# A change to a kernel

A Trainium2 kernel in Tile. Each change is traced through the code before it is run; then its result is given, and at the end why.

## The inputs

From the reference program:

~~~python
D_MODEL = 1024
BATCH = 1
SEQ = 512
DEPTH = 1
GRID_W = 64
CTX_LEN = 256
H_RET = 4
RET_DK = 128
RET_DV = 128
RET_W = H_RET * RET_DV
H_GDN = 4
GDN_DK = 128
GDN_DV = 128
GDN_W = H_GDN * GDN_DV
SHORT_CONV = 3
CHUNK = 128
ROPE_BASE = 10000.0
N_STATE = 2 * RET_W + 2 * GDN_W + 4 * H_GDN
N_QUERY = 2 * RET_W + 2 * GDN_W + 2 * D_MODEL
N_IN = N_STATE + N_QUERY
N_EXPERTS = 64
TOP_K = 8
N_GROUPS = 8
TOPK_GROUPS = 4
D_EXPERT = 256
D_SHARED = 256
ROUTED_SCALE = 2.5
EXPERT_BLOCK = 128
EPS = 1e-6
D_MIX = D_MODEL
CONV_CH = D_MIX // 2
CONV_WIDTH = 31
N_HEADS = 8
HEAD_DIM = (D_MIX - CONV_CH) // N_HEADS
ATTN_W = N_HEADS * HEAD_DIM
NA_ROWS = 8
NA_COLS = 16
QB_W = 16
KB_W = 32
N_EXPERTS_2 = 16
D_EXPERT_2 = 2048
EC_FACTOR = 2
N_MOD = 6
NEG_INF = -1e30
W_IN_COLS = 2 * CONV_CH + 3 * ATTN_W
_drawn_inputs = setup_inputs
def setup_inputs(seed=0):
    out = dict(first_inputs(seed))
    for name, value in second_inputs(seed + 1).items():
        if name != "x":
            out[name + "_2"] = value
    return out
def setup_inputs(seed=0):
    import zlib
    import numpy as np
    out = dict(_drawn_inputs(seed))
    spreads = {}
    factors = {'norm_mix_post': 3.65,
     'norm_ffn_post': 5.486,
     'ret_gn_w': 4.362,
     'gdn_norm_w': 4.1,
     'ctx_2': 3.268,
     'b_mod_2': 4.5,
     'norm_mix_g_2': 8.0,
     'conv_b_2': 8.0,
     'conv_ln_g_2': 8.0,
     'conv_ln_b_2': 8.0,
     'rpb_2': 8.0,
     'norm_ffn_g_2': 8.0}
    for name, (base, spread) in spreads.items():
        noise = np.random.default_rng([zlib.crc32(name.encode()), seed]).standard_normal(out[name].shape)
        drawn = base * np.exp(spread * noise) if base else spread * noise
        out[name] = jnp.asarray(drawn.astype(out[name].dtype))
    for name, factor in factors.items():
        out[name] = (out[name] * factor).astype(out[name].dtype)
    return out
~~~

## The kernel

This version passes the check below. Parts that the changes do not touch are left out, as marked.

~~~python
import itertools
from contextlib import ExitStack
from types import SimpleNamespace
import numpy as np
import concourse.bass as bass
import concourse.tile as tile
from concourse import mybir
from concourse._compat import with_exitstack
F32 = mybir.dt.float32
F32R = mybir.dt.float32r
BF = mybir.dt.bfloat16
I32 = mybir.dt.int32
U32 = mybir.dt.uint32
AF = mybir.ActivationFunctionType
OP = mybir.AluOpType
AX = mybir.AxisListType
PSUM = bass.MemoryType.PSUM
DRAM = bass.MemoryType.DRAM
P = 128
D = 1024
ND = 8
NX = 512
NC_ = 256
# ... lines 24 to 27 left out
NE, FE, CAP, XB = 64, 256, 128, 96
FIRST = 4
FALLING = ((1, 192), (3, 128), (4, 104), (4, 96), (4, 88), (4, 80), (4, 76), (8, 72), (8, 64), (8, 56), (8, 48), (4, 40))
ROOM = [CAP] * FIRST + [c for n, c in FALLING for _ in range(n)]
BLOCKS = [(r, lo, min(c - lo, CAP)) for r, c in enumerate(ROOM) for lo in range(0, c, CAP)]
C_ID, C_UI, C_LI, C_US, C_LS, C_ONE, C_IOTA = range(7)
N_SQ = 7
O_POS = N_SQ * 128
O_NM = O_POS + 8
O_LS8 = O_NM + 4 * 32
O_TOK = O_LS8 + 64
O_ROOM = O_TOK + 4
O_END = O_ROOM + 64
O_COS, O_SIN, O_DF, O_DB = 0, 4 * 64, 4 * 64 + 4 * 128, 4 * 64 + 5 * 128
def make_consts():
    p = np.arange(128)[:, None]
    f = np.arange(128)[None, :]
    sq = np.zeros((N_SQ, 128, 128), np.float32)
    sq[C_ID] = p == f
    sq[C_UI] = p <= f
    sq[C_LI] = p >= f
    sq[C_US] = p < f
    sq[C_LS] = p > f
    sq[C_ONE] = 1.0
    sq[C_IOTA] = f + 0 * p
    tok = np.arange(NX)
    inv = (10000.0 ** (-np.arange(32, dtype=np.float32) / np.float32(32))).astype(np.float32)
    ang = np.concatenate([(tok // 64).astype(np.float32)[:, None] * inv,
                          (tok % 64).astype(np.float32)[:, None] * inv], axis=-1)
    cos = np.cos(ang).astype(np.float32).reshape(4, 128, 64).transpose(1, 0, 2).reshape(128, 256)
    sin = np.sin(ang).astype(np.float32)
    sin = np.concatenate([-sin, sin], axis=-1).reshape(4, 128, 128).transpose(1, 0, 2).reshape(128, 512)
    i = np.arange(128, dtype=np.float32)
    pos = np.zeros((128, 8), np.float32)
    pos[:, 0] = 127 - i
    pos[:, 1] = i
    pos[:, 2] = i + 1
    pos[:, 3] = 128 - i
    pos[:, 4] = 128.0
    pos[:, 5] = i
    pos[:, 6] = [NE - e + (FIRST - e) * 2 ** 17 if e < FIRST else NE - e for e in range(128)]
    room = np.broadcast_to(np.array(ROOM, np.float32), (128, NE))
    nm = np.zeros((128, 4, 32), np.float32)
    for n in range(4):
        b0 = min(max(16 * n - 8, 0), 32)
        for q in range(128):
            gp, r, c8 = q // 64, (q // 8) % 8, q % 8
            qc = 16 * n + 8 * gp + c8
            c0 = min(max(qc - 8, 0), 48)
            for w in range(32):
                kc = b0 + w
                nm[q, n, w] = 0.0 if c0 <= kc < c0 + 16 else -1e30
    ls8 = np.broadcast_to(np.tril(np.ones((8, 8), np.float32), -1).reshape(1, 64), (128, 64))
    tok = i[:, None] + 128.0 * np.arange(4, dtype=np.float32)[None]
    kept = np.concatenate([sq.transpose(1, 0, 2).reshape(128, N_SQ * 128), pos, nm.reshape(128, 128), ls8, tok, room], axis=1)
    first = np.concatenate([cos, sin, np.maximum(f - p, 0), np.maximum(p - f, 0)], axis=1)
    return kept.astype(np.float32), first.astype(np.float32)
R_C, R_CC, R_GMIX, R_GFFN, R_CONV, R_RGN, R_GGN = 0, 8, 16, 24, 32, 68, 72
R_C2, R_CC2, R_GMIX2, R_GFFN2, R_CB2, R_LNG, R_LNB = 76, 84, 92, 100, 108, 112, 116
NE2, FE2, CAP2 = 16, 2048, 64
BIG = float(1 << 20)
NW = 4
# ... lines 90 to 95 stand in the diff
        self.nc = tc.nc
        self.cp = ctx.enter_context(tc.tile_pool(name="cp", bufs=1))
        self.wp = ctx.enter_context(tc.tile_pool(name="wp", bufs=NW))
        self.up = ctx.enter_context(tc.tile_pool(name="up", bufs=1))
        self.pp = ctx.enter_context(tc.tile_pool(name="pp", bufs=8, space=PSUM))
        self.dp = ctx.enter_context(tc.tile_pool(name="dp", bufs=1, space=DRAM))
        self.uid = 0
        self.chains = []
    def nm(self, s):
        self.uid += 1
        return f"{s}_{self.uid}"
    @staticmethod
    def shaped(v, shape):
        if len(shape) == 2:
            return v.rearrange("p (a b) -> p a b", a=shape[0])
        if len(shape) == 3:
            return v.rearrange("p (a b c) -> p a b c", a=shape[0], b=shape[1])
        if len(shape) == 4:
            return v.rearrange("p (a b c d) -> p a b c d", a=shape[0], b=shape[1], c=shape[2])
        return v
    def ps(self, *shape):
        t = self.pp.tile([P, 512], F32, tag="b", name=self.nm("ps"))
        if not shape:
            return t
        return self.shaped(t[:, :int(np.prod(shape))], shape)
    def u(self, *shape, dt=F32, parts=P, name="u"):
        n = int(np.prod(shape))
        words = (n + 1) // 2 if dt == BF else n
        for tag, size, bufs in CLASSES:
            if words <= size:
                break
        else:
            raise ValueError(shape)
        t = self.up.tile([P, size * (2 if dt == BF else 1)], dt, tag=tag, bufs=bufs, name=self.nm(name))
        return self.shaped(t[:parts, :n], shape)
    def wload(self, src):
        t = self.wp.tile([P, 2048], F32, tag="w", name=self.nm("w"))
        n = int(np.prod(src.shape[1:]))
        v = self.shaped(t[:, :n], tuple(src.shape[1:]))
        self.nc.sync.dma_start(v, src)
        return v
    def wrows(self, name, r0, n):
        return self.wload(self.a[name][r0:r0 + n * P].rearrange("(k p) f -> p k f", p=P))
    def wcols(self, name, c0, n):
        return self.wload(self.a[name][:, c0:c0 + n].rearrange("(k p) f -> p k f", p=P))
    def dump(self, name, ap, *idx):
        if name in self.dbg:
            d = self.dbg[name]
            self.nc.sync.dma_start(d[idx] if idx else d, ap)
    def rsqrt(self, x, n, name="rs"):
        nc = self.nc
        y, si, t = self.u(n, name=name), self.u(n, dt=I32, name="rqi"), self.u(n, name="rqu")
        nc.vector.tensor_scalar(si, x.bitcast(I32), 1, None, op0=OP.logical_shift_right)
        nc.vector.tensor_scalar(y.bitcast(I32), si, -1.0, float(0x5F3759DF), op0=OP.mult, op1=OP.add)
        nc.vector.tensor_mul(t, y, y)
        nc.vector.scalar_tensor_tensor(t, t, -0.5, x, op0=OP.mult, op1=OP.mult)
        nc.vector.scalar_tensor_tensor(y, t, 1.5, y, op0=OP.add, op1=OP.mult)
# ... lines 153 to 168 left out
    def acc_mm(self, ps, pairs):
        n = len(pairs)
        for i, (l, r) in enumerate(pairs):
            self.nc.tensor.matmul(ps, l, r, start=(i == 0), stop=(i == n - 1))
    def transposes(self, ps, srcs, parts=P):
        for i, s in enumerate(srcs):
            self.nc.tensor.transpose(ps[:, i], s, self.ident[:parts, :parts])
    def start(self, *gens):
        self.chains += gens
# ... lines 178 to 184 left out
    def dense(self, ps, pairs, every=2):
# ... lines 186 to 197 left out
    def setup(self):
# ... lines 199 to 206 left out
        self.pos = self.cst[:, O_POS:O_NM]
# ... lines 208 to 229 left out
        brow, ps = self.u(512, name="brow"), self.ps()
# ... lines 231 to 274 left out
    def normed_T(self, tiles, A, B, name, perm=False):
        return self.feat_T(self.normed(tiles), A, B, name, perm)
    def normed(self, tiles):
# ... lines 278 to 280 left out
        for t, x in enumerate(tiles):
            y = self.u(D, name="xs")
            nc.vector.tensor_scalar(y, x, rs[:, t:t + 1], None, op0=OP.mult)
            xs.append(y)
# ... lines 285 to 297 left out
    def feat_T(self, xs, A, B, name, perm=False):
# ... lines 299 to 301 left out
        for k in range(ND):
# ... lines 303 to 311 left out
            views.append(big[:, k % per])
# ... lines 313 to 327 left out
        for i, _ in enumerate(self.mod_part("w_mod", 0, cm, mcol, 0, 3)):
# ... lines 329 to 374 left out
        tiles = [(2048, "a")]
# ... lines 376 to 390 left out
    def w_split(self, n, wait):
        for _ in range(wait):
            yield
        if n < len(self.w_groups) and n not in self.w_ready:
# ... lines 395 to 397 left out
            for h in (range(2) if j == 2 else (0,)):
                src = w[:, 4 * h:4 * h + 4] if j == 2 else w[:, :, j * P:(j + 1) * P]
                res.append(self.split(src, (4, 256) if j == 2 else (ND, P), self.nc.gpsimd, "ws"))
# ... lines 401 to 404 left out
        for _ in self.w_split(n, 0):
# ... lines 406 to 411 left out
        ps = self.ps()[:, :n]
# ... lines 413 to 415 left out
        ps = self.ps()[:, :n]
        self.dense(ps, self.three([(w[0][:, k], w[1][:, k]) for k in range(ND)], x), 6 if n == NX else 12)
        return ps
    def gates_ab(self):
        nc = self.nc
        w = self.w_next()[0]
        sb = self.u(NT, parts=16, name="abT")
# ... lines 423 to 434 left out
        be, la, g, gl, eg, egl, et, neg = [new(n) for n in ("be", "la", "g", "gl", "eg", "egl", "et", "neg")]
# ... lines 436 to 438 left out
        nc.vector.tensor_scalar(be, be, 1.0, None, op0=OP.add)
# ... lines 440 to 468 left out
    def gdn_feats(self, g):
# ... lines 470 to 474 left out
        for j in range(2):
            w = self.w_next()[0]
            px, pc = self.feat3(w, self.hx, NX), self.feat3(w, self.hc, NC_)
            self.start(self.gdn_k(g, j, px, pc))
        g.Vx, g.Vc = self.u(2, 4, P, name="gV"), self.u(2, 2, P, name="gV")
        g.Vt = lambda h, n: g.Vx[:, h, n] if n < 4 else g.Vc[:, h, n - 4]
        for j in range(2):
            w = self.w_next()[0]
            px, pc = self.feat3(w, self.hx, NX), self.feat3(w, self.hc, NC_)
            self.start(self.gdn_v(g, j, px, pc))
        for j in range(2):
            self.start(self.gdn_q(g, j, self.feat3(self.w_next()[0], self.hx, NX)))
    def conv_silu(self, parts, ct):
# ... lines 488 to 490 left out
        for ps, n in parts:
# ... lines 492 to 495 left out
            ts.append(t)
        yield
        ths = []
        for t, (_, n) in zip(ts, parts):
            th = self.u(n, name="cvh")
            nc.scalar.activation(th, t, AF.Tanh, scale=0.5)
            ths.append(th)
# ... lines 503 to 508 left out
    def to_rows(self, ts, dsts, scale=1.0):
        pts = []
        for t, d in zip(ts, dsts):
# ... lines 512 to 514 left out
            pts.append(pt)
# ... lines 516 to 518 left out
    def unit_rows(self, dsts, scale):
# ... lines 520 to 522 left out
        for d in dsts:
            cols.append(c)
# ... lines 525 to 539 left out
    def to_cols(self, srcs, dsts):
        pts = []
        for s in srcs:
            pt = self.ps(s.shape[1], P)
            self.transposes(pt, [s[:, i] for i in range(s.shape[1])])
            pts.append(pt)
# ... lines 546 to 549 left out
    def gdn_k(self, g, j, px, pc):
        ts = yield from self.conv_silu([(px, NX), (pc, NC_)], 4 + 2 * g.p + j)
# ... lines 552 to 559 left out
    def gdn_v(self, g, j, px, pc):
        ts = yield from self.conv_silu([(px, NX), (pc, NC_)], 8 + 2 * g.p + j)
        yield from self.to_rows(ts, [g.Vx[:, j], g.Vc[:, j]], 0.5)
        g.v += 1
    def gdn_q(self, g, j, px):
        nc = self.nc
        ts = yield from self.conv_silu([(px, NX)], 2 * g.p + j)
# ... lines 567 to 589 left out
    def gdn_decay(self, g, h):
# ... lines 591 to 597 left out
        for ns in groups:
# ... lines 599 to 601 left out
            pks.append(pk)
        yield
        for pk, ns in zip(pks, groups):
            k = self.u(len(ns), P, name="KK")
            nc.scalar.copy(k, pk)
            KK.append(k)
        for dirn, lm_c, rhs_c, gr in ((0, C_LS, C_UI, groups), (1, C_LI, C_US, groups), (1, C_US, C_LI, groups[:1])):
# ... lines 609 to 615 left out
            for ns in gr:
# ... lines 617 to 619 left out
                pss.append(ps)
            yield
            es = []
            for ps, ns in zip(pss, gr):
                e = self.u(len(ns), P, name="E")
                nc.scalar.activation(e, ps, AF.Exp)
                es.append(e)
# ... lines 627 to 638 left out
    def gdn_chain(self, g):
# ... lines 640 to 646 left out
        for h in range(2):
            for n in range(4):
                self.dump("gdn_o", o[:, 4 * h + n], 2 * g.p + h, slice(n * P, n * P + P))
# ... lines 650 to 658 left out
    def gdn_scan(self, g):
# ... lines 660 to 671 left out
        for step in range(6):
# ... lines 673 to 688 left out
            for i, (d, h) in enumerate(ch):
                n = n_(d)
                R = g.Rx[d][:, 4 * h + n] if n < 4 else g.Rc[d][:, 2 * h + n - 4]
# ... lines 692 to 734 left out
    def out_gate(self, g):
        nc = self.nc
        gz = self.u(2, NX, name="gz")
        for j in range(2):
# ... lines 739 to 741 left out
            g.z.append(gz[:, j])
# ... lines 743 to 756 left out
        ps = self.feat3(self.w_next()[0], self.hx, NX)
        t = self.u(NX, name="gsp")
        nc.scalar.activation(t, ps, AF.Tanh, scale=0.5)
        nc.gpsimd.dma_start(self.gsp[2 * dt_ + br], t)
    def gdn_inverse(self, g):
        nc, Lx, Lc = self.nc, g.Lx, g.Lc
        q = lambda i: slice(32 * i, 32 * i + 32)
# ... lines 764 to 773 left out
        for _ in range(3):
# ... lines 775 to 790 left out
        def part(Ls, nI, d, b0, out):
            L = Ls[d]
            bs = slice(b0, b0 + nI)
            R, X = self.u(nI, P, name="R"), self.u(nI, 64, name="X")
            nc.gpsimd.memset(R, 0.0)
            nc.gpsimd.memset(X, 0.0)
# ... lines 797 to 799 left out
            if d == 0:
                nc.gpsimd.tensor_copy(X[q(0), :, 0:32], Tc[q(0), bs])
                nc.gpsimd.tensor_copy(X[q(1), :, 32:64], Tc[q(1), bs])
            else:
                nc.gpsimd.tensor_copy(X[q(2), :, 0:32], Uc[q(2), bs])
                nc.gpsimd.tensor_copy(X[q(3), :, 32:64], Uc[q(3), bs])
# ... lines 806 to 829 left out
            if d == 0:
                for m in range(2):
                    neg(R[q(2 * m), :, q(2 * m + 1)], p2[q(2 * m)])
                neg(X[q(1), :, 0:32], p2[q(1)])
            else:
                for m in range(2):
                    neg(R[q(2 * m + 1), :, q(2 * m)], p2[q(2 * m + 1)])
                neg(X[q(2), :, 32:64], p2[q(2)])
            yield
            p3 = self.ps(nI, 64)
            for i in range(nI):
                rhs = X[0:64, i] if d == 0 else R[0:64, i, 0:64]
# ... lines 842 to 848 left out
            for i in range(nI):
# ... lines 850 to 852 left out
                else:
                    nc.tensor.matmul(p4[64:128, i], X[64:128, i], Pd[64:128, i], start=True, stop=True,
# ... lines 855 to 861 left out
        parts = [part(Ls, nI, d, b0 + nI * d, out) for Ls, nI, b0, out in ((Lc, 4, 16, g.Rc), (Lx, 8, 0, g.Rx))
                 for d in range(2)]
        live = []
        while parts or live:
            if parts:
                live.append(parts.pop(0))
            live = [x for x in live if next(x, self) is not self]
            yield
    def ret_consts(self):
# ... lines 871 to 888 left out
        for d in range(2):
            s = slice(4 * d, 4 * d + 4)
            for i, pc in enumerate((d, 2 + d, 4)):
                nc.scalar.activation(self.rw[:, i, s], self.lg[:, s], AF.Exp, scale=self.pos[:, pc:pc + 1])
# ... lines 893 to 902 left out
    def ret_feats(self, r):
# ... lines 904 to 909 left out
        for what, ts in (("k", 6), ("v", 6), ("q", 4)):
            w = self.w_next()
            for t in range(ts):
                x, o = (self.hx, t) if t < 4 else (self.hc, t - 4)
                ps = self.ps()[:, :256]
                o = slice(o * P, o * P + P)
                self.dense(ps, self.three([[v[:, o] for v in x[k]] for k in range(ND)],
                                          [[v[:, k % 4] for v in w[k // 4]] for k in range(ND)]), 12)
                if what == "v" or t >= 4:
                    X, C = (r.Vx, r.Vc) if what == "v" else (r.Kx, r.Kc)
                    nc.scalar.copy(X[:, :, t] if t < 4 else C[:, :, t - 4], ps.rearrange("p (h e) -> p h e", h=2))
                else:
                    self.rope(ps, t, (r.Kx if what == "k" else r.Qx)[:, :, t])
    def ret_chain(self, r):
# ... lines 924 to 929 left out
        for h in range(2):
# ... lines 931 to 936 left out
            for i in range(0, 5, 2):
                ns = [[order[d][j] for j in range(i, min(i + 2, 5))] for d in range(2)]
                vws = []
                for d in range(2):
                    for n in ns[d]:
                        vw = self.u(P, name="vw")
                        nc.vector.tensor_scalar(vw, r.Vt(h, n), self.rw[:, 0, 4 * d + hh:][:, :1], None, op0=OP.mult)
                        vws.append(vw)
# ... lines 945 to 981 left out
            for n in range(4):
                self.dump("ret_o", oh[:, n], hh, slice(n * P, n * P + P))
# ... lines 984 to 993 left out
        for i in range(8):
            nc.vector.tensor_scalar(o[:, i], o[:, i], mv[:, i, 0:1], rs[:, i:i + 1], op0=OP.subtract, op1=OP.mult)
        yield
        yield from self.gated(r, o, 0, 0)
    def mix_out(self):
        nc = self.nc
        mT, parts = [self.u(2, NX, name="mT") for _ in range(4)], []
        raw = [[self.wrows(n, 256 * i, 2) for i in range(2)] for n in ("w_gdn_out", "w_ret_out")]
        for br in (1, 0):
# ... lines 1003 to 1011 left out
            for dt_ in range(8):
# ... lines 1013 to 1018 left out
                else:
# ... lines 1020 to 1024 left out
                    if dt_ % 2:
                        hi, lo = self.split(mT[dt_ // 2], (2, NX), name="mp")
                        parts += [(hi[:, j], lo[:, j]) for j in range(2)]
        return parts
    def mix_rows(self):
        nc, mcol = self.nc, self.mcol
        gb = self.load_bcast("norm_mix_post")
        G = self.bcast_row(mcol[:, 16:24, 0], "G1")
        self.tick()
        nc.gpsimd.tensor_scalar(gb, gb, 0.5, None, op0=OP.mult)
        nc.gpsimd.tensor_mul(G, G, gb)
        A = self.mod_cols(self.col[:, R_GFFN:R_GFFN + 8], mcol, 4, 0, "f1")
        rows = [G]
        for cols, n in ((A, "Ar"), (mcol[:, 24:32, 0], "Br")):
            rows.append(self.bcast_row(cols, n))
            self.tick()
        return rows
    def square_split(self, raw, hf, wait):
        if hf == 0:
            self.wsq = [[], []]
        for w in raw:
            for _ in range(wait):
                yield
            hi, lo = self.split(w[:, :, hf * 512:hf * 512 + 512], (2, 512), self.nc.gpsimd, "wq")
            self.wsq[hf] += [(hi[:, j], lo[:, j]) for j in range(2)]
    def square_mm(self, x, raw, step):
        for hf in range(2):
            while len(self.wsq[hf]) < ND:
                self.tick()
            if hf == 0:
                self.start(self.square_split(raw, 1, 2))
            for t in range(4):
                ps = self.ps()
                self.dense(ps, self.three([[v[:, t * P:(t + 1) * P] for v in x[k]] for k in range(ND)], self.wsq[hf]), 6)
                step(t, hf, ps)
    def phase_b(self):
        nc, a, cp, mcol, mT = self.nc, self.a, self.cp, self.mcol, self.mT
        self.h2d = self.dp.tile([NX, D], F32, name="h2d")
        self.acc = self.dp.tile([NX, D], F32, name="acc")
        self.x1 = [self.u(D, name="xr") for _ in range(4)]
        for t in range(4):
            nc.scalar.dma_start(self.x1[t], a["x"][t * P:(t + 1) * P])
        G, Ar, Br = self.rows1
        self.route_setup()
        hT, mixed = [None] * 4, [[self.u(2, name="ss")] for _ in range(4)]
        def step(t, hf, ps):
            m = self.u(512, name="mx")
            nc.scalar.activation(self.u(512, name="junk2"), ps, AF.Square, scale=0.5, accum_out=mixed[t][0][:, hf:hf + 1])
            nc.vector.tensor_mul(m, ps, G[:, hf * 512:hf * 512 + 512])
            mixed[t].append(m)
            if hf:
                hT[t] = self.u(ND, P, name="h2T")
                self.start(self.to_experts(t, mixed[t], Ar, Br, hT[t]))
        self.square_mm(mT, self.wo, step)
        self.xg = [self.u(D, name="xg") for _ in range(4)]
        for t in self.xg:
            nc.gpsimd.memset(t, 0.0)
        wsh = self.wcols("w_sh_gate", 0, 256), self.wcols("w_sh_up", 0, 256), self.wrows("w_sh_down", 0, 2)
        raw = {e: self.expert_loads(e, e) for e in range(EARLY)}
        st = {}
# ... lines 1085 to 1096 stand in the diff
                self.slots(FIRST if b < FIRST else b + 4)
            while nxt < min(n, b + 4) and nxt in self.table:
                st[nxt] = self.ex_gather(nxt)
                nxt += 1
            while nl < min(n, b + 1 + AHEAD):
                r, lo, _ = BLOCKS[nl]
                if lo == 0:
                    raw[r] = self.expert_loads(r if r < FIRST else self.expert_at(nl - FIRST), r)
                nl += 1
            if b == 0:
                ws[0] = self.expert_split(raw.pop(0))
            if b < n:
                cur = ws[BLOCKS[b][0]]
                st[b]["wd"] = cur[2]
                if b + 1 < n and BLOCKS[b + 1][1] == 0:
                    r = BLOCKS[b + 1][0]
                    ws[r] = self.expert_split(raw.pop(r))
                self.ex_gu(st[b], cur[0], 0)
            if b > 0:
                self.ex_hT(st[b - 1])
            if b < n:
                self.ex_gu(st[b], cur[1], 1)
            if b + 1 < n:
                self.ex_T(st[b + 1])
# ... lines 1121 to 1126 stand in the diff
                gb = self.load_bcast("norm_ffn_post")
                G = self.bcast_row(mcol[:, 40:48, 0], "G2")
                nc.gpsimd.tensor_mul(G, G, gb)
        wkv = [self.wcols("w_in_2", 1536 + 256 * i, 256) for i in range(2)]
        self.overflow()
        wkv += [self.wcols("w_in_2", 1536 + 256 * i, 256) for i in (2, 3)]
        ys = [self.u(D, name="moe") for _ in range(4)]
        for t in range(4):
            nc.sync.dma_start(ys[t], self.acc[t * P:(t + 1) * P])
            self.dump("moe1", ys[t], slice(t * P, t * P + P))
        self.x2 = self.x1
        self.hp = []
        self.start(self.to_mixer(ys, G))
        self.kv_done = False
        self.w_stream("w_in_2", [(c + 256 * i + P * j, "a") for i in range(2) for j in range(2) for c in (512, 0)] +
                      [(c + 256 * i, m) for i in range(2) for c, m in ((1024, "c"), (1536, "c"), (2048, "r"))], 3)
        for i in range(3):
            self.w_fetch(i)
        self.ctx2_kv(wkv)
        for n in range(2):
            for _ in self.w_split(n, 0):
                pass
        self.kv_done = True
        self.drain()
    def to_mixer(self, ys, G):
        nc, mcol = self.nc, self.mcol2
        st = []
        for p in range(2):
            ss = self.u(2, name="ss")
            for i in range(2):
                nc.scalar.activation(self.u(D, name="junk"), ys[2 * p + i], AF.Square, accum_out=ss[:, i:i + 1])
            st.append(ss)
        for p in range(2):
            nc.vector.tensor_scalar(st[p], st[p], 1.0 / D, EPS, op0=OP.mult, op1=OP.add)
            rs, ss = self.rsqrt(st[p], 2), self.u(2, name="ss")
            for i in range(2):
                y, x = ys[2 * p + i], self.x2[2 * p + i]
                nc.vector.scalar_tensor_tensor(y, y, rs[:, i:i + 1], G, op0=OP.mult, op1=OP.mult)
                (nc.vector if i else nc.gpsimd).tensor_add(x, x, y)
                self.dump("x2", x, slice((2 * p + i) * P, (2 * p + i) * P + P))
                nc.scalar.activation(self.u(D, name="junk"), x, AF.Square, accum_out=ss[:, i:i + 1])
            st[p] = ss
            yield
        for p in range(2):
            nc.vector.tensor_scalar(st[p], st[p], 1.0 / D, EPS, op0=OP.mult, op1=OP.add)
            rs = self.rsqrt(st[p], 2)
            for i in range(2):
                t = 2 * p + i
                if i:
                    nc.scalar.activation(ys[t], self.x2[t], AF.Copy, scale=rs[:, i:i + 1])
                else:
                    nc.vector.tensor_scalar(ys[t], self.x2[t], rs[:, i:i + 1], None, op0=OP.mult)
            yield
        while not self.kv_done:
            yield
        B, self.hp = mcol[:, 0:8, 0], []
        for k in range(ND):
# ... lines 1184 to 1192 left out
            self.hp.append((hi[:, k % 2], lo[:, k % 2]))
    def to_experts(self, t, mixed, Ar, Br, hT):
# ... lines 1195 to 1201 left out
        for hf in range(2):
            h = slice(hf * 512, hf * 512 + 512)
# ... lines 1204 to 1213 left out
        self.dump("h2", mix, slice(t * P, t * P + P))
# ... lines 1215 to 1225 left out
        ps = self.ps()
        lg = ps[:, :NE]
        self.acc_mm(lg, [(hT[:, k], self.wr[:, k]) for k in range(ND)])
        yield
        yield from self.route(t, lg)
    def rows_T(self, tiles, bigs, name, wait):
# ... lines 1232 to 1241 left out
        for _ in range(wait):
            yield
        for k in range(ND):
            if k % per == 0:
                bigs.append(self.u(per, n * P, name=name))
# ... lines 1247 to 1250 left out
    def route_setup(self):
# ... lines 1252 to 1262 left out
        nc.vector.tensor_copy(self.sconst[:, :, 0], self.pos[:, 5:6].to_broadcast([P, 4]))
# ... lines 1264 to 1269 left out
        self.room = self.u(NE, parts=NE, name="room")
        nc.scalar.dma_start(self.room, a["consts"][:NE, O_ROOM:])
        self.ready = self.routed = 0
        self.sorted, self.table = False, {}
    def route(self, t, lg):
# ... lines 1275 to 1296 left out
        nc.vector.tensor_reduce(keep, gt, axis=AX.X, op=OP.add)
        nc.vector.tensor_scalar(keep, keep, 4.0, None, op0=OP.is_lt)
# ... lines 1299 to 1305 left out
        nc.vector.tensor_scalar(self.selb[:, t], sel, -2e30, None, op0=OP.is_lt)
        nc.vector.tensor_scalar(sel, sel, -2e30, None, op0=OP.is_lt)
        yield
        pp = self.ps()
        self.acc_mm(pp[:, :NE], [(self.mk[:, 1], self.selb[:, i]) for i in range(t)] + [(self.mk[:, 0], self.selb[:, t])])
        wts, ws = self.wts[:, t], self.u(1, name="ws")
        nc.vector.tensor_mul(wts, sc, sel)
        nc.vector.tensor_reduce(ws, wts, axis=AX.X, op=OP.add)
# ... lines 1314 to 1328 left out
    def slot_mm(self, ps, G, aux):
        self.acc_mm(ps[:, 0:3], [(G[:, t], self.sconst[:, t]) for t in range(4)])
        self.acc_mm(ps[:, 3:6], [(G[:, t], aux[:, t]) for t in range(4)])
# ... lines 1332 to 1343 left out
        for _ in self.slots_steps(b0):
            pass
    def slots_steps(self, b0):
# ... lines 1347 to 1350 left out
        ps = self.shaped(bank[:, :6 * n], (n, 6))
        for i in range(n):
            G.append(self.u(4, P, dt=BF, name="G"))
# ... lines 1354 to 1388 left out
    def expert_loads(self, e, r):
        a, e = self.a, slice(e, e + 1) if isinstance(e, int) else bass.ds(e, 1)
# ... lines 1391 to 1395 left out
    def ex_gather(self, b, table=None):
# ... lines 1397 to 1399 left out
        self.nc.gpsimd.indirect_dma_start(out=xg, out_offset=None, in_=self.h2d,
                                          in_offset=bass.IndirectOffsetOnAxis(ap=idx, axis=0),
# ... lines 1402 to 1405 left out
        for raw, eng in zip(w, lo):
            hi, low = self.split(raw, (4, FE), eng, name="we")
            out += [(hi[:, k], low[:, k]) for k in range(4)]
        return out
    def ex_T(self, s):
        nc, c = self.nc, s["c"]
        s["xT"] = []
        for h in range(2):
            pt = self.ps(4, c)
            self.transposes(pt, [s["xg"][:, (4 * h + k) * P:(4 * h + k + 1) * P] for k in range(4)], c)
            hi, lo = self.split(pt, (4, c), name="xT")
            s["xT"] += [(hi[:, k], lo[:, k]) for k in range(4)]
    def ex_gu(self, s, w, i):
        nc, c = self.nc, s["c"]
        if i == 0:
            s["ps"] = self.ps(2, FE)[:c]
        self.dense(s["ps"][:, i], self.three(s["xT"], w), ND)
        if i == 1:
            h = s["h"] = self.u(FE, name="eh")[:c]
            nc.scalar.activation(h, s["ps"][:, 0], AF.Silu)
            nc.vector.tensor_mul(h, h, s["ps"][:, 1])
    def ex_hT(self, s):
        nc, c = self.nc, s["c"]
        pt = self.ps(2, c)
        self.transposes(pt, [s["h"][:, k * P:(k + 1) * P] for k in range(2)], c)
        s["hT"] = self.u(2, c, name="ehT")
        nc.vector.tensor_copy(s["hT"], pt)
    def ex_down(self, s):
        nc, c = self.nc, s["c"]
        y = self.u(D, name="ey")[:c]
        for hf in range(2):
            ps = self.ps()[:c]
            self.acc_mm(ps, [(s["hT"][:, k], s["wd"][k][:, hf * 512:(hf + 1) * 512]) for k in range(2)])
            if hf == 0:
                nc.scalar.activation(y[:, 0:512], ps, AF.Copy, scale=s["sw"])
            else:
                nc.vector.tensor_scalar(y[:, 512:], ps, s["sw"], None, op0=OP.mult)
        nc.gpsimd.indirect_dma_start(out=self.acc, out_offset=bass.IndirectOffsetOnAxis(ap=s["idx"], axis=0),
                                     in_=y, in_offset=None, bounds_check=NX - 1, oob_is_err=False, compute_op=OP.add)
    def shared(self, hT, wg, wu, wd):
        nc = self.nc
        hs = self.u(2, NX, name="hsh")
        for t in range(4):
            for _ in range(16):
                if self.ready <= t:
                    self.tick()
            for j in range(2):
                ps = self.ps(2, P)
                for i, w in enumerate((wg, wu)):
                    self.dense(ps[:, i], [(w[:, k, j * P:(j + 1) * P], hT[t][:, k]) for k in range(ND)], 8)
                h = hs[:, j, t * P:(t + 1) * P]
                nc.scalar.activation(h, ps[:, 0], AF.Silu)
                nc.vector.tensor_mul(h, h, ps[:, 1])
        for t in range(4):
            y = self.u(D, name="ysh")
            for hf in range(2):
                ps = self.ps()
# ... lines 1463 to 1470 stand in the diff
        key, place = self.u(1, parts=NE, name="okey"), self.u(1, parts=NE, name="oplace")
        keys, R = self.u(NE, parts=NE, name="okeys"), self.u(FIRST + NE, parts=NE, name="orank")
        nc.gpsimd.memset(R, 0.0)
        nc.scalar.copy(self.cnt, pc[:NE, 0:1])
        nc.vector.scalar_tensor_tensor(key, pc[:NE, 0:1], float(2 * NE), self.pos[:NE, 6:7], op0=OP.mult, op1=OP.add)
        nc.vector.tensor_copy(keys, pc[:NE, NE:2 * NE])
        yield
        pT, wT = self.u(NX, parts=NE, name="pmT"), self.u(NX, parts=NE, name="wT")
        kr = self.ps()
        nc.tensor.transpose(kr[:NE, 0:NE], self.pos[:NE, 6:7].to_broadcast([NE, NE]), self.ident[:NE, :NE])
        nc.vector.scalar_tensor_tensor(keys, keys, float(2 * NE), kr[:NE, 0:NE], op0=OP.mult, op1=OP.add)
        nc.vector.tensor_scalar(keys, keys, key, None, op0=OP.is_gt)
        nc.vector.tensor_reduce(place, keys, axis=AX.X, op=OP.add)
        nc.vector.tensor_scalar(R[:, 1:NE + 1], self.sq(C_IOTA)[:NE, 0:NE], place, None, op0=OP.is_equal)
        room = self.u(1, parts=NE, name="oroom")
        nc.vector.tensor_mul(keys, R[:, 1:NE + 1], self.room)
        nc.vector.tensor_reduce(room, keys, axis=AX.X, op=OP.add)
        nc.vector.tensor_copy(R[:, FIRST:FIRST + 1], R[:, FIRST + 1:FIRST + 2])
        for src, dst in ((self.pm, pT), (self.wts, wT)):
            pt = self.ps()
            for t in range(4):
                nc.tensor.transpose(pt[:NE, t * P:(t + 1) * P], src[:, t], self.ident)
            nc.scalar.copy(dst, pt[:NE])
            yield
        nb = len(BLOCKS) - FIRST
        Rs = R[:, FIRST:NE + 1]
        four = self.u(NE // 4, parts=NE, name="four")
        Rp = R[:, FIRST:].rearrange("p (g i) -> p g i", i=4)
        nc.vector.scalar_tensor_tensor(four, Rp[:, :, 3], float(NE), Rp[:, :, 2], op0=OP.mult, op1=OP.add)
        for i in (1, 0):
            nc.vector.scalar_tensor_tensor(four, four, float(NE), Rp[:, :, i], op0=OP.mult, op1=OP.add)
        nc.tensor.matmul(kr[0:1, NE:NE + NE // 4], self.pos[:NE, 5:6], four, start=True, stop=True)
        self.order = self.u(NE // 4, parts=1, dt=I32, name="order")
        nc.vector.tensor_copy(self.order, kr[0:1, NE:NE + NE // 4])
        ps = self.ps(2, 4, nb)
        for i, src in enumerate((pT, wT)):
            for t in range(4):
                nc.tensor.matmul(ps[:, i, t], src[:, t * P:(t + 1) * P], Rs, start=True, stop=True)
        self.pms, self.auxs = self.u(4, nb, name="pms"), self.u(4, nb, 3, dt=BF, name="auxs")
        w = self.u(4, nb, name="wsr")
        nc.scalar.copy(self.pms, ps[:, 0])
        nc.vector.tensor_copy(w, ps[:, 1])
# ... lines 1513 to 1520 stand in the diff
        for b in range(4):
            nc.vector.tensor_tensor(ge[:, b:b + 1], self.cnt, los[:, b:b + 1], op=OP.is_gt)
        nc.vector.tensor_reduce(ex, ge, axis=AX.X, op=OP.add)
        yield
        pe = self.ps()
        nc.tensor.matmul(pe[:NE, 0:1], self.sq(C_US)[:NE, :NE], ex, start=True, stop=True)
        nc.tensor.matmul(pe[0:1, 1:2], ex, self.ones[:NE, 0:1], start=True, stop=True)
        yield
        nc.vector.tensor_copy(exb, pe[:NE, 0:1])
        self.nX = self.cp.tile([1, 1], I32, name="nX")
        nc.vector.tensor_copy(self.nX, pe[0:1, 1:2])
        iox = self.sq(C_IOTA)[:NE, 0:XB]
        M = self.u(4, XB, parts=NE, name="ovM")
        vs = []
        for b in range(4):
            t = self.u(1, parts=NE, name="ovt")
            nc.vector.tensor_scalar(t, exb, float(b), None, op0=OP.add)
            nc.vector.tensor_scalar(M[:, b], iox, t, ge[:, b:b + 1], op0=OP.is_equal, op1=OP.mult)
            m, m2 = self.u(NX, parts=NE, name="ovm"), self.u(NX, parts=NE, name="ovm2")
            nc.vector.tensor_scalar(m, pT, los[:, b:b + 1], None, op0=OP.is_ge)
            nc.vector.tensor_scalar(m2, pT, los[:, b + 1:b + 2], None, op0=OP.is_lt)
            nc.vector.tensor_mul(m, m, m2)
            nc.vector.tensor_scalar(m2, pT, los[:, b:b + 1], 1.0, op0=OP.subtract, op1=OP.add)
            nc.vector.tensor_mul(m2, m2, m)
            nc.vector.tensor_mul(m, m, wT)
            vs.append((m2, m))
            yield
        px, pw = self.ps(4, XB), self.ps(4, XB)
        for t in range(4):
            self.acc_mm(px[:, t], [(vs[b][0][:, t * P:(t + 1) * P], M[:, b]) for b in range(4)])
            self.acc_mm(pw[:, t], [(vs[b][1][:, t * P:(t + 1) * P], M[:, b]) for b in range(4)])
        yield
        xk = self.u(XB, 8, name="xk")
        nc.vector.tensor_scalar(xk[:, :, 0:4].rearrange("p x t -> p t x"), px, -1.0, None, op0=OP.add)
        nc.vector.tensor_copy(xk[:, :, 4:8].rearrange("p x t -> p t x"), pw)
        nc.tensor.matmul(pe[0:1, 32:32 + 4 * XB], self.pos[:NE, 5:6], M.rearrange("p b x -> p (b x)"), start=True, stop=True)
        yield
        ef, ei = self.u(XB, parts=1, name="eidf"), self.u(XB, dt=I32, parts=1, name="eid")
        pe4 = pe[0:1, 32:32 + 4 * XB].rearrange("p (b x) -> p x b", b=4)
        nc.vector.tensor_reduce(ef, pe4, axis=AX.X, op=OP.add)
        nc.vector.tensor_copy(ei, ef)
        self.xkd = self.dp.tile([XB, P, 8], F32, name="xkd")
        self.xed = self.dp.tile([XB, 1], I32, name="eidd")
        nc.scalar.dma_start(self.xkd.rearrange("x p t -> p x t"), xk)
        nc.scalar.dma_start(self.xed.rearrange("x o -> o x"), ei)
    def over_slots(self, k8):
        nc = self.nc
        aux, r = self.u(4, 1, 3, dt=BF, name="oaux"), self.u(4, 1, name="ores")
        self.w_parts(aux, k8[:, 4:8].rearrange("p (t o) -> p t o", o=1), r)
        G = self.u(4, P, dt=BF, name="G")
        nc.vector.tensor_tensor(G, self.iota4, k8[:, 0:4, None].to_broadcast([P, 4, P]), op=OP.is_equal)
        ps = self.ps(1, 6)
        self.slot_mm(ps[:, 0], G, aux[:, :, 0])
        return self.slot_cols(ps, 1)
    def overflow(self):
        nc, tc = self.nc, self.tc
        n = nc.values_load(self.nX, min_val=0, max_val=XB)
        with tc.For_i(0, n, 1) as x:
            k8 = self.u(8, name="k8")
            nc.sync.dma_start(k8, self.xkd[bass.ds(x, 1)].rearrange("o p t -> p (o t)"))
            cell = self.u(1, dt=I32, parts=1, name="cell")
            nc.sync.dma_start(cell, self.xed[bass.ds(x, 1)])
            wg, wu, wd = self.expert_split(self.expert_loads(nc.sync.value_load(cell, min_val=0, max_val=NE - 1), 0))
            idx, sw = self.over_slots(k8)
            s = self.ex_gather(0, (idx, sw))
            s["wd"] = wd
            self.ex_T(s)
            self.ex_gu(s, wg, 0)
            self.ex_gu(s, wu, 1)
            self.ex_hT(s)
            self.ex_down(s)
    def ctx2_rows(self):
        nc, a, cp = self.nc, self.a, self.cp
        ct = [self.u(D, name="ct2") for _ in range(2)]
        for t in range(2):
            nc.scalar.dma_start(ct[t], a["ctx_2"][t * P:(t + 1) * P])
        gm, mcol = self.col[:, R_GMIX2:R_GMIX2 + 8], self.mcol2
        self.A2x = self.mod_cols(gm, mcol, 1, 0, "x2")
        Ac = self.mod_cols(gm, mcol, 1, 1, "c2")
        crow = self.u(P, name="crow")
        nc.scalar.dma_start(crow, a["conv_rows"])
        yield
        xs = self.normed(ct)
        yield
        self.hc2 = self.feat_T(xs, Ac, mcol[:, 0:8, 1], "hc2")
        yield
        self.cw = cp.tile([P, P], F32, name="cw")
        pt = self.ps(1, P)
        self.transposes(pt, [crow])
        nc.scalar.copy(self.cw, pt[:, 0])
    def ctx2_kv(self, w):
        nc, hc = self.nc, self.hc2
        self.kc = self.u(4, NC_, name="kc")
        self.vc = self.u(2, 512, name="vc")
        for i in range(2):
            for j in range(2):
                ps = self.feat(w[i], j, hc, NC_)
                nc.scalar.copy(self.kc[:, 2 * i + j], ps)
        for i in range(2):
            for t in range(2):
# ... lines 1621 to 1630 left out
    def conv_mixer(self, h):
# ... lines 1632 to 1634 left out
        for i in range(2):
            vs = []
            for j in range(2):
# ... lines 1638 to 1643 left out
                vs.append(v)
            ys.append(self.u(2, NX, name="cy"))
            taps.append(self.conv_taps(i, vs, ys[i]))
# ... lines 1647 to 1650 left out
    def conv_taps(self, i, vs, y):
        nc = self.nc
        for k in range(31):
            for j in range(2):
                tap = self.cw[:, 4 * k + 2 * i + j:][:, :1]
                if k == 0:
                    nc.vector.tensor_scalar(y[:, j], vs[j][:, 0:NX], tap, None, op0=OP.mult)
                else:
                    nc.vector.scalar_tensor_tensor(y[:, j], vs[j][:, k:k + NX], tap, y[:, j], op0=OP.mult, op1=OP.add)
            yield
    def conv_tail(self, ys):
# ... lines 1662 to 1684 left out
        for t in range(4):
            x = yt[t // 2][:, t % 2]
            nc.vector.tensor_scalar(x, x, mv[:, t, 0:1], rs[:, t:t + 1], op0=OP.subtract, op1=OP.mult)
            yield
        self.yc = []
        for ct in range(4):
# ... lines 1691 to 1704 left out
            self.yc.append([v[:, ct % 2] for v in yc])
            yield
    def attn_proj(self, h, taps):
# ... lines 1708 to 1713 left out
        def half(i):
# ... lines 1715 to 1720 left out
            for t in range(4):
                ps, o = self.ps()[:, :256], slice(t * P, t * P + P)
# ... lines 1723 to 1725 left out
            c = slice(256 * i, 256 * i + 256)
# ... lines 1727 to 1729 left out
        for _ in half(0):
            next(taps, None)
        for _ in taps:
            pass
        return (qT, kT, ((Vt[0], Vt[1]), (Vb[0], Vb[1]), (Vb[1], Vb[2]), (Vt[2], Vt[3]))), half(1)
    def attention(self, qkv, dense, fill):
# ... lines 1736 to 1740 left out
        st, bts, pos, sums = {}, {}, {}, {}
# ... lines 1742 to 1753 left out
        def scores(u):
# ... lines 1755 to 1762 left out
            nc.vector.tensor_reduce(mx, ps, axis=AX.X, op=OP.max, negate=True)
# ... lines 1764 to 1770 left out
        def turn(u):
            pt = self.ps(4, P)
            self.transposes(pt, [st[u]["e"][:, c * P:(c + 1) * P] for c in range(4)])
            pT = st[u]["pT"] = self.u(4, P, name="apT")
            nc.scalar.copy(pT, pt)
        def values(u):
            hd, n = units[u]
            if n == 0:
                pos[hd] = self.ps(4, 64)
            vs = [x[:, 64 * hd:64 * hd + 64] for x in vloc[n]] + [self.vc[:, c, 64 * hd:64 * hd + 64] for c in range(2)]
            self.acc_mm(pos[hd][:, n], [(st[u]["pT"][:, c], vs[c]) for c in range(4)])
            del st[u]
            if n == 3:
                sm = sums.pop(hd)
                nc.vector.reciprocal(sm, sm)
                for t in range(2):
                    nc.vector.tensor_mul(ot[t][:, :, 64 * hd:64 * hd + 64], pos[hd][:, 2 * t:2 * t + 2],
                                         sm[:, 2 * t:2 * t + 2, None].to_broadcast([P, 2, 64]))
        def gather(pr):
# ... lines 1790 to 1797 left out
            self.ya.append([v[:, pr % 2] for v in ya])
# ... lines 1799 to 1827 left out
        for _ in fill:
            pass
    def phase_d(self):
# ... lines 1831 to 1835 left out
        for i in range(4):
            self.dump("yconv", y[i][0].bitcast(F32), slice(i * P, i * P + P))
            self.dump("yattn", y[4 + i][0].bitcast(F32), slice(i * P, i * P + P))
# ... lines 1839 to 1842 left out
        aff = self.u(NX, parts=NE2, name="aff")
# ... lines 1844 to 1848 left out
        self.acc_mm(shift, [(mcol[:, 24 + k:25 + k, 0].to_broadcast([P, P]), wr[:, k]) for k in range(ND)])
# ... lines 1850 to 1854 left out
        def step(t, hf, ps):
            hh, m = slice(hf * 512, hf * 512 + 512), self.u(512, name="mx")
# ... lines 1857 to 1874 left out
        dst, ps = self.u(512, name=name), self.ps(4, P)
# ... lines 1876 to 1883 left out
    def afford(self, t, hf, ss, Ar, Br, hs, w, lsh, xT, aff):
# ... lines 1885 to 1897 left out
        ps = self.ps()
        self.acc_mm(ps[:, :NE2], [(xT[:, k], w[:, k]) for k in range(ND)])
# ... lines 1900 to 1902 left out
        nc.vector.tensor_reduce(mx, lg, axis=AX.X, op=OP.max, negate=True)
# ... lines 1904 to 1913 left out
        self.dump("h4", h, slice(t * P, t * P + P))
    def rank2(self, cur):
        nc, cp = self.nc, self.cp
        v = self.u(CAP2, parts=NE2, name="tval")
        for r in range(8):
            s = slice(8 * r, 8 * r + 8)
            nc.vector.max(v[:, s], cur)
            nx = self.u(NX, parts=NE2, name="affr")
# ... lines 1922 to 1926 left out
        nc.vector.tensor_scalar(selb, pt, -1e29, None, op0=OP.is_lt)
        nc.vector.tensor_scalar(sel, pt, -1e29, None, op0=OP.is_lt)
        pp = self.ps(4, NE2)
        for t in range(4):
            self.acc_mm(pp[:, t], [(self.mk2[:, 1], selb[:, i]) for i in range(t)] + [(self.mk2[:, 0], selb[:, t])])
# ... lines 1932 to 1934 left out
    def expert2_in(self, e, hs):
# ... lines 1936 to 1940 left out
        px = self.ps()
        for t in range(4):
            for j in range(2):
                nc.tensor.matmul(px[64 * j:64 * j + 64], Gt[:, t], hs[t][:, 512 * j:512 * j + 512],
                                 start=(t == 0), stop=(t == 3), tile_position=(0, 64 * j))
        xg, xT = self.u(4, P, name="xg2"), self.u(2, 4, CAP2, name="xT2")
        nc.vector.tensor_copy(xg.rearrange("p a b -> p (a b)"), px)
# ... lines 1948 to 1995 left out
        py = self.ps()
# ... lines 1997 to 2040 left out
def layout(inputs):
# ... lines 2042 to 2048 left out
    d["b_rows"] = np.concatenate([f("b_mod")[0].reshape(48, 128), f("b_mod_2")[0].reshape(48, 128),
                                  np.zeros((32, 128), np.float32)], axis=0)
# ... lines 2051 to 2055 left out
    rows = np.concatenate([v.reshape(-1, 128) for v in r], axis=0)
    d["rows"] = np.concatenate([rows, np.zeros((128 - rows.shape[0], 128), np.float32)], axis=0)
    d["heads"] = np.concatenate([f("ret_log_decay").ravel(), f("gdn_a_log").ravel(), f("gdn_dt_bias").ravel()])
    cw = f("conv_w_2")[0].reshape(124, 128)
    d["conv_rows"] = np.concatenate([cw, np.zeros((4, 128), np.float32)], axis=0)
# ... lines 2061 to 2078 left out
~~~

## The check

Each version is built for the chip and then run in the instruction-level simulator with its race detector on. The run must end, and the outputs must be finite and agree with the reference within bounds. A version can fail by a data race, a semaphore race, a deadlock, NaN or inf, wrong values, a read of memory that it has not written, or a refusal by the build. The simulator fills memory that was never written with NaN and refuses most reads of bytes that still belong to an earlier tile. Tile gives a tile its slot at its first write; tiles of one tag take their slots in the order in which the code first writes them, while other ready work may be reordered; a deadlock over slots is found when the kernel is built. The race detector takes semaphore waits and drains, with what follows from them, as order. Queue order serves between TensorE's matmuls and transposes, except in the row-tile case below; on another engine it does not order a compute instruction's write after an earlier compute instruction's read, whatever the distance. It also counts as data races, when nothing orders them, two engines on one PSUM bank and 32-partition quadrant, reads included; two matmuls from different row tiles of one tiling mode into one bank and quadrant; and two Pool instructions in which different Q7 cores both read or both write the same 16 partitions, the cores being counted from each operand's start partition. A wait on an engine's compute instruction covers its earlier compute instructions. Most reads of SBUF or PSUM bytes last written under another tensor's name are refused, padding included.

## Change 1, to the kernel above

~~~diff
--- before.py
+++ after.py
@@ -90,6 +90,10 @@
 AHEAD, EARLY = 1, 2
 TAPS = 16
 CLASSES = (("z", 64, 12), ("s", 128, 24), ("u1", 256, 8), ("u2", 512, 12), ("u4", 1024, 30))
+def slowly(steps, n):
+    for _ in steps:
+        for _ in range(n):
+            yield
 class K:
     def __init__(self, ctx, tc, a, out, dbg, stop):
         self.ctx, self.tc, self.a, self.out, self.dbg, self.stop = ctx, tc, a, out, dbg or {}, stop
@@ -1085,12 +1089,11 @@
         self.start(self.first(st))
         self.shared(hT, *wsh)
         self.drain()
-        self.plan = self.over_plan()
         n, nxt, nl, ws = len(BLOCKS), 2, EARLY, {}
         for b in range(n + 1):
             if b == 0:
                 self.ex_T(st[0])
-                self.start(self.plan)
+                self.start(self.sort_plan())
             while b + 2 == FIRST and not self.sorted:
                 self.tick()
             if b + 2 == FIRST or b >= FIRST and b % 4 == 0 and b + 4 < n:
@@ -1121,6 +1124,8 @@
             if b > 0:
                 self.ex_down(st.pop(b - 1))
             self.tick()
+            if b == 8:
+                self.start(slowly(self.over_plan(), 4))
             if b == n - 13:
                 self.start(self.ctx2_rows())
             if b == n - 5:
@@ -1463,8 +1468,8 @@
                 self.dense(ps, [(hs[:, k, t * P:(t + 1) * P], wd[:, k, hf * 512:(hf + 1) * 512]) for k in range(2)], 2)
                 nc.scalar.copy(y[:, hf * 512:(hf + 1) * 512], ps)
             nc.scalar.dma_start(self.acc[t * P:(t + 1) * P], y)
-    def over_plan(self):
-        nc, a = self.nc, self.a
+    def sort_plan(self):
+        nc = self.nc
         pc = self.ps()
         self.acc_mm(pc[:NE, 0:1], [(self.selb[:, t], self.mk[:, 1, 0:1]) for t in range(4)])
         self.acc_mm(pc[:NE, NE:2 * NE], [(self.mk[:, 1, :NE], self.selb[:, t]) for t in range(4)])
@@ -1513,8 +1518,10 @@
         nc.vector.tensor_scalar(self.pms[:, :, 1], self.pms[:, :, 1], -float(CAP), None, op0=OP.add)
         yield
         self.w_parts(self.auxs, w, self.u(4, nb, name="wres"))
-        self.sorted = True
-        yield
+        self.sorted, self.own = True, (room, pT, wT)
+    def over_plan(self):
+        nc, a = self.nc, self.a
+        room, pT, wT = self.own
         ge, ex, exb, los = [self.u(n, parts=NE, name="ovc") for n in (4, 1, 1, 5)]
         for b in range(5):
             nc.vector.tensor_scalar(los[:, b:b + 1], room, float(CAP * b), None, op0=OP.add)
~~~

### Trace

1. The diff, hunk by hunk.
 - `slowly(steps, n)` is new: after each yield of the inner generator it yields `n` times. No buffers.
 - In `phase_b`, `self.plan` goes and `self.start(self.sort_plan())` starts at b = 0. PSUM tag `b`, pool tags z, s, u1, u2.
 - At b = 8, `self.start(slowly(self.over_plan(), 4))` starts the second half.
 - `over_plan` is renamed `sort_plan`, without `a`.
 - The generator is cut: `self.sorted, self.own = True, (room, pT, wT)` ends the first. The new `over_plan` takes those three tiles back and goes on with `ge, ex, exb, los`, `M`, `vs`, `pe`, `px`, `pw`, `xk`, `xkd`, `xed`, `self.nX`.

2. Are the handed-over tiles written before they are read? `room` is written by `nc.vector.tensor_reduce(room, keys, ...)`, and `pT`, `wT` by `nc.scalar.copy(dst, pt[:NE])`, all inside `sort_plan`. `while b + 2 == FIRST and not self.sorted` ticks at b = 2 until `sort_plan` has reached its end, so `self.own` exists long before b = 8. `self.cnt` comes from `sort_plan` too. Names and bytes are in order.

3. Does `self.nX` exist before `overflow`? The call is after the loop. The new plan has nine segments, so about 33 ticks, against 56 remaining blocks. It finishes in time, provided a tick advances each chain (the body of `tick` is left out).

4. Does `sort_plan` lose anything by having no last yield? The final segment sets `sorted` and then ends, which is an ordinary generator end. No instruction rode on the removed `yield`.

5. PSUM: `pe` keeps one bank from segment 2 to segment 9, about 28 ticks. Beside it a block needs one bank for `s["ps"]`, two for `ex_T`, one for `ex_hT` and up to two for `ex_down`. These are short-lived and 8 banks are available, so nothing forces a cycle there.

6. Slots of tag u2: 512 words, 12 bufs. What lives there?
 - `pT`, `wT`: `self.u(NX, ...)`, 512 words each, 2 slots. Their last reads are in the b = 3 trip of the `vs` loop.
 - `self.auxs`: 4·61·3 = 732 bf16 = 366 words, 1 slot. (BLOCKS has 65 entries, since only the 192 room splits in two; nb = 61.) It feeds the slot tables for the later blocks.
 - `M`: 4·96 = 384 words, 1 slot, read by the `px`/`pw` matmuls.
 - `m`, `m2`: 512 words each, and both are kept by `vs.append((m2, m))` until `px`/`pw`: 2 slots per trip, 8 in all.
 - `xT` in `ex_T`: `self.split(pt, (4, c), name="xT")` gives hi and lo for two halves. With 4·c above 256 words that is 4 tiles of u2. The body of `split` is left out; `.bitcast(F32)` on such a hi part points to 4-byte elements.
 The plan alone peaks at 2 + 1 + 1 + 8 = 12, the whole tag.

7. Which blocks put `xT` in u2? BLOCKS 0–3 have c = 128, 4 is 128, 5 is 64, 6–8 are 128, 9–12 are 104, 13–16 are 96. For block 12, 4·104 = 416 words, so u2. The plan now runs alongside exactly these blocks.

8. Where do the plan's segments fall? Each `ex_gu` passes 24 products to `dense` with every = 8, taken as three ticks per half. With the loop's own `self.tick()`, that is 7 per block, with `ex_T` between the sixth and the seventh. The chain starts after block 8's tick.
 - Segment k runs at tick 1 + 4(k − 1). Segment 1 (`ge`) is t1, segment 2 (`pe`) t5, segment 3 (`M` and `m`,`m2` of b = 0) t9, b = 1 at t13, b = 2 at t17, b = 3 at t21, `px` at t25.
 - Block 9 has t1–t7; block 10 t8–t14; block 11 t15–t21; block 12 t22–t28.
 - `ex_T(11)` lies between t13 and t14, and `ex_T(12)` between t20 and t21.

9. At `ex_T(11)`: `pT`, `wT`, `auxs`, `M`, four of `vs` = 8, plus 4 = 12. It fits, with nothing spare. At t17 the third pair must wait for `xT` of block 11, whose readers (`ex_gu` of block 11) need no later u2 tile, so it gets its slots.

10. At `ex_T(12)`: `pT`, `wT`, `auxs`, `M`, six of `vs` = 10, plus 4 = 14 against 12. The first half's hi and lo take the last two slots; the second half's pair has none. Can any of the 12 be released first?
 - `pT` and `wT` need the b = 3 trip, which writes its `m`, `m2`. Those come after the second-half `xT` in the tag's first-write order.
 - `M` and the six `vs` need `px`/`pw`, which read the b = 3 pair as well.
 - `auxs` is needed on. Even without counting it, 13 exceeds 12.
 - The first-half `xT` is read by `ex_gu` of block 12, in both halves. The first group cannot finish without the second half, and the second group follows it into the same PSUM tile.
 Every holder but `auxs`, which is needed on, waits on the blocked tile or on one queued behind it. Reordering ready work does not help, because first writes within a tag keep code order.

11. Does this depend on the tick count? With two ticks per `dense`, a block has 5, and `ex_T` falls between t19 and t20, still inside t17–t21. The old plan left one tick between these trips, so an `ex_T` seldom fell there; four ticks nearly always catch one.

12. Ranking: data, names and PSUM hold. The u2 cycle between `xT` of block 12 and the last `m`, `m2` pair is independent of run timing, and is met when slots are assigned in the build. The forecast is a deadlock over slots. The remaining doubt is in the unprinted `tick`, `dense` and `split`.

Verdict before the run: it deadlocks (chance of passing: 14 in 100).

### Result

The version deadlocked.

~~~text
DeadlockException: Deadlock detected!
Tile xTh_1902_9151 (needed by I-9153, InstTensorCopy from kernel.py::166) is waiting for a slot of tag 'u2' of pool 'up' (bufs=12); all of that tag's slots are held by auxs_1582_7635, ovM_1859_8938, ovm2_1862_8943, ovm2_1867_8991, ovm2_1894_9098, ovm_1861_8942, ovm_1866_8990, ovm_1893_9097, pmT_1572_7578, wT_1573_7579, xTh_1899_9142, xTl_1900_9143.
Tile wd_1950_9388 (needed by I-9390, InstDMACopy from kernel.py::1392) is waiting for a slot of tag 'u4' of pool 'up' (bufs=30); all of that tag's slots are held by wd_1881_9049, wd_1882_9050, wd_1922_9238, wd_1923_9239, weh_1883_9053, weh_1885_9057, weh_1887_9061, weh_1889_9065, weh_1924_9242, weh_1926_9246, weh_1928_9250, weh_1930_9254, wel_1884_9054, wel_1886_9058, wel_1888_9062, wel_1890_9066, wel_1925_9243, wel_1927_9247, wel_1929_9251, wel_1931_9255, wu_1948_9384, wu_1949_9385, xg_1435_6934, xg_1436_6935, xg_1437_6936, xg_1438_6937, xr_1331_6459, xr_1332_6460, xr_1333_6461, xr_1334_6462.
If the tiles on a line above must be live at the same time, raise bufs= for their tag or give some of them another tag.
  line 2082, in kernel: with tile.TileContext(nc, schedule_with_timeline_sim=True) as tc:
~~~

## Trying a fix

Step 10 found it: `xTh_1902_9151` lacks a slot of u2's 12, held by `pmT`, `wT`, `auxs`, `ovM`, six `ovm`/`ovm2` and `xTh_1899_9142`, `xTl_1900_9143`. The plan alone needs 12, so the slow half must start where `xT` has left u2.

~~~diff
--- before.py
+++ after.py
@@ -1125,5 +1125,5 @@
                 self.ex_down(st.pop(b - 1))
             self.tick()
-            if b == 8:
+            if b == 36:
                 self.start(slowly(self.over_plan(), 4))
             if b == n - 13:
~~~

From block 37 on c is at most 64, so each `xT` takes 256 words or fewer, in u1; u2 then serves the plan's 12 tiles alone. About 33 ticks end near block 41, before `ctx2_rows` at 52. `room`, `pT` and `wT` are held longer, and `pT`, `wT` and `auxs` leave nine u2 slots for two blocks' eight `xT` tiles. Risks are `xk` in the crowded u4, `slots` beside the plan in z, and the unprinted bodies; the printed counts weigh towards a pass. Chance of passing: 80 in 100.

The patched version passed the check.

The run confirms that starting the slow half at b = 36 clears the slot deadlock and the rest of the check; it was not run on a chip. The patch cures the fault for the check. It gives up the overlap with blocks 9 to 13 and holds `room`, `pT` and `wT` longer. "must start where `xT` has left u2" is too strong: building the masks per 128 tokens would shrink the pairs. The tick positions rest on the left-out `tick` and `dense`.

## Why change 1 failed

`self.u` sends 257 to 512 words to tag `u2`, and a tag's tiles get their slots at their first writes, in code order, so a tile written later cannot help an earlier one to a slot. Before the change one tick separated the plan's trips, so likely no `ex_T` with four `u2` tiles fell between the last two.

On a chip. The build stops while the instructions are being ordered, so no program exists and nothing reaches a chip.

The trace in hindsight. Step 10 decided it. One clause is too strong: step 11's "four ticks nearly always catch one". At step 8's seven ticks per block, a gap of four ticks catches an `ex_T` in four positions of seven, and the gap between the first two trips caught none. Steps 8 and 11 rested on a guess at the left-out `dense` and `tick`. The printed ids fit step 8, but the message does not number the block, so block 12 stays likely. Step 11's "seldom" about the old plan was not tested by a run. The result also settles that `split` makes both parts `u2` tiles.

To carry over. When a generator that holds pool tiles across yields is slowed or moved, add its held tiles of each tag to those that the main loop holds or first-writes between two of its steps, at every point where the loop can fall. Where the sum exceeds the tag's bufs, check whether some holder can be released without the blocked tile or one later in the same tag's order.
